# The float32r all-ones operand of the modulation-row sums: how it is declared in SBUF and how the matmuls name it

A Trainium2 kernel in raw Bass, reviewed for correctness before it was run.

## The reference

~~~python
import math
import jax, jax.numpy as jnp
from jax import lax
import numpy as np
D_MODEL = 1024
BATCH = 1
SEQ = 256
DEPTH = 2
CHUNK = 64
N_MIXERS = 2
N_A_LAYERS = (DEPTH + 1) // 2
N_B_LAYERS = DEPTH // 2
EPS = 1e-6
RET_HEADS = 4
RET_QK_DIM = D_MODEL // RET_HEADS
RET_V_DIM = 2 * RET_QK_DIM
RET_V_WIDTH = RET_HEADS * RET_V_DIM
RET_IN_WIDTH = 2 * D_MODEL + 2 * RET_V_WIDTH
ROPE_BASE = 10000.0
SGU_BLOCK = 128
SGU_GROUPS = 8
SGU_FFN = 6 * D_MODEL
SGU_HALF = SGU_FFN // 2
SGU_GROUP_DIM = SGU_HALF // SGU_GROUPS
PEER_HEADS = 8
PEER_NKEYS = 128
PEER_EXPERTS = PEER_NKEYS * PEER_NKEYS
PEER_KEY_DIM = 256
PEER_HALF = PEER_KEY_DIM // 2
PEER_TOPK = 16
PEER_TOKEN_BLOCK = 128
def rmsnorm(x, gain):
    x32 = x.astype(jnp.float32)
    y = x32 * lax.rsqrt(jnp.mean(x32 * x32, axis=-1, keepdims=True) + EPS)
    return (y * gain.astype(jnp.float32)).astype(x.dtype)
def layernorm(x, gain, bias):
    x32 = x.astype(jnp.float32)
    mu = jnp.mean(x32, axis=-1, keepdims=True)
    xc = x32 - mu
    y = xc * lax.rsqrt(jnp.mean(xc * xc, axis=-1, keepdims=True) + EPS)
    return (y * gain.astype(jnp.float32) + bias.astype(jnp.float32)).astype(x.dtype)
def modulate(h, shift, scale):
    return h * (1 + scale[:, None, :]) + shift[:, None, :]
def rotary(x, positions):
    half = x.shape[-1] // 2
    inv_freq = 1.0 / (ROPE_BASE ** (jnp.arange(half, dtype=jnp.float32) / half))
    ang = positions.astype(jnp.float32)[..., None] * inv_freq
    cos = jnp.cos(ang)[:, :, None, :]
    sin = jnp.sin(ang)[:, :, None, :]
    x32 = x.astype(jnp.float32)
    x1, x2 = x32[..., :half], x32[..., half:]
    return jnp.concatenate([x1 * cos - x2 * sin, x1 * sin + x2 * cos], axis=-1)
def retention_mixer(h, positions, w_in, w_out):
    B, S, _ = h.shape
    nc = S // CHUNK
    H, Dk, Dv = RET_HEADS, RET_QK_DIM, RET_V_DIM
    proj = h @ w_in
    q, k, v, g = jnp.split(proj, [D_MODEL, 2 * D_MODEL, 2 * D_MODEL + RET_V_WIDTH], axis=-1)
    q = rotary(q.reshape(B, S, H, Dk), positions)
    k = rotary(k.reshape(B, S, H, Dk), positions) * (Dk ** -0.5)
    v = v.reshape(B, S, H, Dv).astype(jnp.float32)
    log_gamma = jnp.log(1.0 - 2.0 ** (-5.0 - jnp.arange(H, dtype=jnp.float32)))
    idx = jnp.arange(CHUNK, dtype=jnp.float32)
    d_intra = jnp.exp(log_gamma[:, None, None] * jnp.abs(idx[:, None] - idx[None, :]))
    xi = jnp.exp(log_gamma[None, :] * (idx[:, None] + 1.0))
    zeta = jnp.exp(log_gamma[None, :] * (CHUNK - 1.0 - idx[:, None]))
    gamma_chunk = jnp.exp(log_gamma * CHUNK)
    def to_chunks(t):
        return jnp.moveaxis(t.reshape(B, nc, CHUNK, H, t.shape[-1]), 1, 0)
    def step(state, inp):
        qi, ki, vi = inp
        scores = jnp.einsum('bihd,bjhd->bhij', qi, ki) * d_intra[None]
        intra = jnp.einsum('bhij,bjhe->bihe', scores, vi)
        cross = jnp.einsum('bihd,bhde->bihe', qi * xi[None, :, :, None], state)
        state = state * gamma_chunk[None, :, None, None] + jnp.einsum(
            'bjhd,bjhe->bhde', ki * zeta[None, :, :, None], vi)
        return state, intra + cross
    state0 = jnp.zeros((B, H, Dk, Dv), jnp.float32)
    _, y = lax.scan(step, state0, (to_chunks(q), to_chunks(k), to_chunks(v)))
    y = jnp.moveaxis(y, 0, 1).reshape(B, S, H, Dv)
    y = y * lax.rsqrt(jnp.mean(y * y, axis=-1, keepdims=True) + EPS)
    y = y.reshape(B, S, RET_V_WIDTH).astype(h.dtype)
    return (jax.nn.silu(g) * y) @ w_out
def sgu_mixer(h, w_in, b_in, ln_g, ln_b, w_s, b_s, w_out):
    B, S, _ = h.shape
    nb = S // SGU_BLOCK
    z = jax.nn.gelu(h @ w_in + b_in)
    u, v = jnp.split(z, 2, axis=-1)
    v = layernorm(v, ln_g, ln_b)
    pos_chunk = jnp.arange(SGU_BLOCK) // CHUNK
    mask = (pos_chunk[None, :] <= pos_chunk[:, None]).astype(w_s.dtype)
    vb = v.reshape(B, nb, SGU_BLOCK, SGU_GROUPS, SGU_GROUP_DIM)
    s = jnp.einsum('gij,bnjgc->bnigc', w_s * mask[None], vb) + b_s.T[None, None, :, :, None]
    s = s.reshape(B, S, SGU_HALF)
    return (u * s) @ w_out
def peer_ffn(h, w_query, sub_keys, expert_u, expert_v):
    B, S, D = h.shape
    T = B * S
    Hh, K = PEER_HEADS, PEER_TOPK
    ht = h.reshape(T, D)
    q = (ht @ w_query).reshape(T, Hh, 2, PEER_HALF).astype(jnp.float32)
    scores = jnp.einsum('thpd,hpkd->thpk', q, sub_keys.astype(jnp.float32))
    s_top, i_top = lax.top_k(scores, K)
    cand = (s_top[:, :, 0, :, None] + s_top[:, :, 1, None, :]).reshape(T, Hh, K * K)
    cand_idx = (i_top[:, :, 0, :, None] * PEER_NKEYS + i_top[:, :, 1, None, :]).reshape(T, Hh, K * K)
    best, pos = lax.top_k(cand, K)
    expert_idx = jnp.take_along_axis(cand_idx, pos, axis=-1)
    gates = jax.nn.softmax(best, axis=-1).astype(h.dtype)
    nb = T // PEER_TOKEN_BLOCK
    def block(args):
        xb, idx, g = args
        u = expert_u[idx]
        a = jax.nn.gelu(jnp.einsum('tkd,td->tk', u, xb)) * g
        return jnp.einsum('tk,tkd->td', a, expert_v[idx])
    out = lax.map(block, (ht.reshape(nb, PEER_TOKEN_BLOCK, D),
                          expert_idx.reshape(nb, PEER_TOKEN_BLOCK, Hh * K),
                          gates.reshape(nb, PEER_TOKEN_BLOCK, Hh * K)))
    return out.reshape(B, S, D)
def first_inputs(seed: int = 0) -> dict:
    key = jax.random.key(seed)
    ks = jax.random.split(key, 24)
    f32 = jnp.float32
    D = D_MODEL
    def nrm(k, shape, scale):
        return jax.random.normal(k, shape, f32) * scale
    return {
        "x": nrm(ks[0], (BATCH, SEQ, D), 1.0),
        "c": nrm(ks[1], (BATCH, D), 1.0),
        "positions": jnp.broadcast_to(jnp.arange(SEQ, dtype=jnp.int32), (BATCH, SEQ)),
        "norm_mix": 1.0 + nrm(ks[2], (DEPTH, D), 0.05),
        "norm_ffn": 1.0 + nrm(ks[3], (DEPTH, D), 0.05),
        "ada_w": nrm(ks[4], (DEPTH, D, 6 * D), 0.5 * D ** -0.5),
        "ada_b": nrm(ks[5], (DEPTH, 6 * D), 0.02),
        "ret_w_in": nrm(ks[6], (N_A_LAYERS, D, RET_IN_WIDTH), D ** -0.5),
        "ret_w_out": nrm(ks[7], (N_A_LAYERS, RET_V_WIDTH, D), RET_V_WIDTH ** -0.5),
        "sgu_w_in": nrm(ks[8], (N_B_LAYERS, D, SGU_FFN), D ** -0.5),
        "sgu_b_in": nrm(ks[9], (N_B_LAYERS, SGU_FFN), 0.02),
        "sgu_ln_g": 1.0 + nrm(ks[10], (N_B_LAYERS, SGU_HALF), 0.05),
        "sgu_ln_b": nrm(ks[11], (N_B_LAYERS, SGU_HALF), 0.02),
        "sgu_w_s": nrm(ks[12], (N_B_LAYERS, SGU_GROUPS, SGU_BLOCK, SGU_BLOCK), SGU_BLOCK ** -0.5),
        "sgu_b_s": 1.0 + nrm(ks[13], (N_B_LAYERS, SGU_GROUPS, SGU_BLOCK), 0.1),
        "sgu_w_out": nrm(ks[14], (N_B_LAYERS, SGU_HALF, D), SGU_HALF ** -0.5),
        "peer_w_query": nrm(ks[15], (DEPTH, D, PEER_HEADS * PEER_KEY_DIM), D ** -0.5),
        "peer_sub_keys": nrm(ks[16], (DEPTH, PEER_HEADS, 2, PEER_NKEYS, PEER_HALF), PEER_HALF ** -0.5),
        "peer_u": nrm(ks[17], (DEPTH, PEER_EXPERTS, D), D ** -0.5),
        "peer_v": nrm(ks[18], (DEPTH, PEER_EXPERTS, D), 0.5),
        "norm_final": 1.0 + nrm(ks[19], (D,), 0.05),
    }
def first_block(x, c, positions, norm_mix, norm_ffn, ada_w, ada_b, ret_w_in, ret_w_out,
              sgu_w_in, sgu_b_in, sgu_ln_g, sgu_ln_b, sgu_w_s, sgu_b_s, sgu_w_out,
              peer_w_query, peer_sub_keys, peer_u, peer_v, norm_final):
    c_act = jax.nn.silu(c)
    for layer in range(DEPTH):
        mod = c_act @ ada_w[layer] + ada_b[layer]
        sh1, sc1, g1, sh2, sc2, g2 = jnp.split(mod, 6, axis=-1)
        h = modulate(rmsnorm(x, norm_mix[layer]), sh1, sc1)
        j = layer // N_MIXERS
        if layer % N_MIXERS == 0:
            y = retention_mixer(h, positions, ret_w_in[j], ret_w_out[j])
        else:
            y = sgu_mixer(h, sgu_w_in[j], sgu_b_in[j], sgu_ln_g[j], sgu_ln_b[j],
                          sgu_w_s[j], sgu_b_s[j], sgu_w_out[j])
        x = x + g1[:, None, :] * y
        h = modulate(rmsnorm(x, norm_ffn[layer]), sh2, sc2)
        x = x + g2[:, None, :] * peer_ffn(h, peer_w_query[layer], peer_sub_keys[layer],
                                          peer_u[layer], peer_v[layer])
    return rmsnorm(x, norm_final)
DEPTH_2 = 1
MEM_LEN = 256
ATT_WIDTH = D_MODEL // 2
HEAD_DIM = 64
N_ATT_HEADS = ATT_WIDTH // HEAD_DIM
CONV_WIDTH = D_MODEL - ATT_WIDTH
CONV_K = 3
DILATED_PATTERNS = ((128, 1), (512, 4), (2048, 16))
N_MEM_HEADS = 4
MEM_HEAD_DIM = D_MODEL // N_MEM_HEADS
D_FF = 4 * D_MODEL
NORM_EPS = 1e-6
NEG_INF = -1e30
IN_COLS = 3 * ATT_WIDTH + 3 * CONV_WIDTH
def rms_norm(x, g):
    xf = x.astype(jnp.float32)
    y = xf * lax.rsqrt(jnp.mean(xf * xf, axis=-1, keepdims=True) + NORM_EPS)
    return (y * g.astype(jnp.float32)).astype(x.dtype)
def dilated_window_attention(q, k, v, window, dilation):
    b, s, h, e = q.shape
    steps = window // dilation
    span = steps * dilation
    s_pad = -(-s // span) * span
    nb = s_pad // span
    pad = ((0, 0), (0, s_pad - s), (0, 0), (0, 0))
    def blocks(t):
        return jnp.pad(t, pad).reshape(b, nb, steps, dilation, h, e)
    def with_prev(t):
        prev = jnp.pad(t, ((0, 0), (1, 0), (0, 0), (0, 0), (0, 0), (0, 0)))[:, :-1]
        return jnp.concatenate([prev, t], axis=2)
    qb = blocks(q)
    kk = with_prev(blocks(k))
    vv = with_prev(blocks(v))
    scale = 1.0 / math.sqrt(e)
    scores = jnp.einsum('bnqrhe,bnkrhe->bnrhqk', qb, kk).astype(jnp.float32) * scale
    i = jnp.arange(steps)[:, None]
    j = jnp.arange(2 * steps)[None, :]
    band = (j >= i) & (j <= i + steps)
    has_prev = (jnp.arange(nb) > 0)[:, None, None]
    valid = band[None] & (has_prev | (j[None] >= steps))
    scores = jnp.where(valid[None, :, None, None], scores, NEG_INF)
    lse = jax.nn.logsumexp(scores, axis=-1)
    p = jnp.exp(scores - lse[..., None]).astype(v.dtype)
    o = jnp.einsum('bnrhqk,bnkrhe->bnqrhe', p, vv)
    o = o.reshape(b, s_pad, h, e)[:, :s]
    lse = jnp.transpose(lse, (0, 1, 4, 2, 3)).reshape(b, s_pad, h)[:, :s]
    return o, lse
def short_gated_conv(bg, cg, xc, conv_w):
    u = cg * xc
    up = jnp.pad(u, ((0, 0), (CONV_K - 1, 0), (0, 0)))
    s = u.shape[1]
    conv = sum(up[:, tap:tap + s] * conv_w[tap] for tap in range(CONV_K))
    return bg * conv
def hybrid_mixer(h, w_in, conv_w, g_attn_out, g_conv_out, w_out):
    b, s, _ = h.shape
    proj = h @ w_in
    q, k, v, bg, cg, xc = jnp.split(proj, 6, axis=-1)
    q = q.reshape(b, s, N_ATT_HEADS, HEAD_DIM)
    k = k.reshape(b, s, N_ATT_HEADS, HEAD_DIM)
    v = v.reshape(b, s, N_ATT_HEADS, HEAD_DIM)
    outs, lses = [], []
    for window, dilation in DILATED_PATTERNS:
        o, lse = dilated_window_attention(q, k, v, window, dilation)
        outs.append(o)
        lses.append(lse)
    mix_w = jax.nn.softmax(jnp.stack(lses, axis=0), axis=0)
    attn = jnp.einsum('pbsh,pbshe->bshe', mix_w, jnp.stack(outs, axis=0).astype(jnp.float32))
    attn = attn.astype(h.dtype).reshape(b, s, ATT_WIDTH)
    conv = short_gated_conv(bg, cg, xc, conv_w)
    merged = jnp.concatenate([rms_norm(attn, g_attn_out), rms_norm(conv, g_conv_out)], axis=-1)
    return merged @ w_out
def memory_cross_attention(h, mem_n, w_q_mem, w_kv_mem, w_o_mem):
    b, s, _ = h.shape
    q = (h @ w_q_mem).reshape(b, s, N_MEM_HEADS, MEM_HEAD_DIM)
    kv = mem_n @ w_kv_mem
    k, v = jnp.split(kv, 2, axis=-1)
    k = k.reshape(b, MEM_LEN, N_MEM_HEADS, MEM_HEAD_DIM)
    v = v.reshape(b, MEM_LEN, N_MEM_HEADS, MEM_HEAD_DIM)
    scores = jnp.einsum('bshe,bmhe->bhsm', q, k).astype(jnp.float32) / math.sqrt(MEM_HEAD_DIM)
    p = jax.nn.softmax(scores, axis=-1).astype(v.dtype)
    o = jnp.einsum('bhsm,bmhe->bshe', p, v).reshape(b, s, D_MODEL)
    return o @ w_o_mem
def squared_relu_mlp(h, w_up, w_down):
    a = jax.nn.relu(h @ w_up)
    return (a * a) @ w_down
def second_inputs(seed: int = 0) -> dict:
    key = jax.random.key(seed)
    ks = jax.random.split(key, 17)
    f32 = jnp.float32
    def dense(k, fan_in, shape, gain=1.0):
        return jax.random.normal(k, shape, f32) * (gain * fan_in ** -0.5)
    def gain(k, n):
        return 1.0 + 0.02 * jax.random.normal(k, (n,), f32)
    return {
        "x": jax.random.normal(ks[0], (BATCH, SEQ, D_MODEL), f32),
        "mem": jax.random.normal(ks[1], (BATCH, MEM_LEN, D_MODEL), f32),
        "g_mix": gain(ks[2], D_MODEL),
        "w_in": dense(ks[3], D_MODEL, (D_MODEL, IN_COLS)),
        "conv_w": dense(ks[4], CONV_K, (CONV_K, CONV_WIDTH)),
        "g_attn_out": gain(ks[5], ATT_WIDTH),
        "g_conv_out": gain(ks[6], CONV_WIDTH),
        "w_out": dense(ks[7], D_MODEL, (D_MODEL, D_MODEL), 0.5),
        "g_xattn": gain(ks[8], D_MODEL),
        "g_mem": gain(ks[9], D_MODEL),
        "w_q_mem": dense(ks[10], D_MODEL, (D_MODEL, D_MODEL)),
        "w_kv_mem": dense(ks[11], D_MODEL, (D_MODEL, 2 * D_MODEL)),
        "w_o_mem": dense(ks[12], D_MODEL, (D_MODEL, D_MODEL), 0.5),
        "g_mlp": gain(ks[13], D_MODEL),
        "w_up": dense(ks[14], D_MODEL, (D_MODEL, D_FF)),
        "w_down": dense(ks[15], D_FF, (D_FF, D_MODEL), 0.5),
        "g_final": gain(ks[16], D_MODEL),
    }
def second_block(x, mem, g_mix, w_in, conv_w, g_attn_out, g_conv_out, w_out,
              g_xattn, g_mem, w_q_mem, w_kv_mem, w_o_mem,
              g_mlp, w_up, w_down, g_final):
    for _ in range(DEPTH_2):
        x = x + hybrid_mixer(rms_norm(x, g_mix), w_in, conv_w, g_attn_out, g_conv_out, w_out)
        x = x + memory_cross_attention(rms_norm(x, g_xattn), rms_norm(mem, g_mem),
                                       w_q_mem, w_kv_mem, w_o_mem)
        x = x + squared_relu_mlp(rms_norm(x, g_mlp), w_up, w_down)
    return rms_norm(x, g_final)
def setup_inputs(seed=0):
    out = dict(first_inputs(seed))
    for name, value in second_inputs(seed + 1).items():
        if name != "x":
            out[name + "_2"] = value
    return out
def reference(
    x, c, positions, norm_mix, norm_ffn, ada_w, ada_b, ret_w_in, ret_w_out, sgu_w_in, sgu_b_in,
    sgu_ln_g, sgu_ln_b, sgu_w_s, sgu_b_s, sgu_w_out, peer_w_query, peer_sub_keys, peer_u,
    peer_v, norm_final, mem_2, g_mix_2, w_in_2, conv_w_2, g_attn_out_2, g_conv_out_2, w_out_2,
    g_xattn_2, g_mem_2, w_q_mem_2, w_kv_mem_2, w_o_mem_2, g_mlp_2, w_up_2, w_down_2, g_final_2,
):
    x = first_block(
        x, c, positions, norm_mix, norm_ffn, ada_w, ada_b, ret_w_in, ret_w_out, sgu_w_in,
        sgu_b_in, sgu_ln_g, sgu_ln_b, sgu_w_s, sgu_b_s, sgu_w_out, peer_w_query, peer_sub_keys,
        peer_u, peer_v, norm_final,
    )
    return second_block(
        x, mem_2, g_mix_2, w_in_2, conv_w_2, g_attn_out_2, g_conv_out_2, w_out_2, g_xattn_2,
        g_mem_2, w_q_mem_2, w_kv_mem_2, w_o_mem_2, g_mlp_2, w_up_2, w_down_2, g_final_2,
    )
_drawn_inputs = setup_inputs
def setup_inputs(seed=0):
    import zlib
    import numpy as np
    out = dict(_drawn_inputs(seed))
    spreads = {}
    factors = {'sgu_b_in': 4.619,
     'sgu_ln_g': 4.043,
     'sgu_ln_b': 7.774,
     'g_mix_2': 3.757,
     'g_attn_out_2': 8.0,
     'g_conv_out_2': 8.0,
     'g_xattn_2': 8.0,
     'g_mem_2': 8.0,
     'g_mlp_2': 4.993,
     'g_final_2': 2.736}
    for name, (base, spread) in spreads.items():
        noise = np.random.default_rng([zlib.crc32(name.encode()), seed]).standard_normal(out[name].shape)
        drawn = base * np.exp(spread * noise) if base else spread * noise
        out[name] = __import__('jax').numpy.asarray(drawn.astype(out[name].dtype))
    for name, factor in factors.items():
        out[name] = (out[name] * factor).astype(out[name].dtype)
    return out
~~~

## The kernel before

This version passed the check below.

Parts that the change does not touch are left out, as marked.

~~~python
import collections
from contextlib import ExitStack
import numpy as np
import concourse.bass as bass
from concourse import mybir
F32 = mybir.dt.float32
F32R = mybir.dt.float32r
BF16 = mybir.dt.bfloat16
I32 = mybir.dt.int32
U32 = mybir.dt.uint32
ALU = mybir.AluOpType
ACT = mybir.ActivationFunctionType
AX_X = mybir.AxisListType.X
P = 128
D = 1024
S = 256
TT = S // P
KD = D // P
EPS = 1e-6
CHUNK = 64
RET_HEADS = 4
RET_QK = D // RET_HEADS
ROPE_BASE = 10000.0
HALF = 3072
CU = HALF // P
GROUPS = 8
PEER_HEADS = 8
TOPK = 16
NKEYS = 128
EXPERTS = NKEYS * NKEYS
PICKS = PEER_HEADS * TOPK
UNITS = TT * PEER_HEADS
HEADS = 8
HD = 64
MEM_HEADS = 4
NEG = -1e30
LOWEST = -3.0e38
R = 4
RH = 4
BN = 512
BK = 4
ROW_SLOTS = 9
DOTS = 16
DIAGS = 4
STEPS = 16
LEAD = 7
ATT_PAIRS = 4
WS_UNIT = 6
OPEN_AT = 68
KV_UNIT = 4
PIECES = tuple(range(8, 56, 3))
TAKE_AT = {1: 2, 2: 31, 3: 55}
HIGH_AT = {20: 6, 32: 7, 44: 8, 56: 9}
LOW_AT = {5: 4, 12: 5, 21: 6, 33: 7, 45: 8, 57: 9}
EXIT_AT = 170
ROOT_AT = 184
TURN_AT = 200
MEM_AT = (63, 69)
MEM_NORM_AT = 22
TILE_AT = (216, 224)
IN_TERMS = (4, 5, 6, 8, 9, 10)
# ... lines 62 to 64 left out
PI_SAFE = 3.1415925
NORM = {0: 0, 1: 1, 2: 2, 3: 3, 6: 4, 5: 5, 7: 6, 8: 7, 9: 8}
HALF_OF = {1: 1, 3: 2, 9: 3}
BY_HALVES = (7, 8)
ALL = [(t, g) for t in range(TT) for g in range(2)]
# ... lines 70 to 97 left out
MODS = [(0, 1), (0, 0), (1, 0), (1, 1), (0, 2), (0, 3), (0, 4), (0, 5), (1, 2), (1, 3), (1, 4), (1, 5)]
MOD = {name: v for v, name in enumerate(MODS)}
STAGED = (6 * [[("arena", 20480), ("arena", 21504), ("mod", 4), ("mod", 5)]])[2:] + 2 * [[("arena", 20480), ("arena", 21504), ("arena", 17920), ("arena", 18944)]] \
    + 2 * [[("arena", 24576), ("mod", 4), ("mod", 5)]] + [[("arena", 24576), ("mod", 5)], [("arena", 21504), ("arena", 22528), ("arena", 23552)]]
SUMMED = [0, 1, 2, 3, 4, 5, 3, 3, 4, 5]
# ... lines 103 to 111 left out
RET_ADAS = [(0, 0)] + 3 * [(1, 1)] + 6 * [(2, 2)] + [(2, 2), (2, 1)]
RET_LATER = (1, 1, 2, 2, 2, 3)
SUM_AT = {66: 2, 74: 3}
FILL = {2: 4, 5: 7}
# ... lines 116 to 150 left out
def two_blocks(nc, w, out):
    MATS = matrices(w)
    blocks, first_block_of = [], {}
    for name, ap, kt, ns in MATS:
        inner = len(ns) if name == ("w_out",) else 1
        for n in ns:
            first_block_of[name + (n,)] = len(blocks) + (n if inner > 1 else ns.index(n) * (kt // BK))
        places = [(n, kb) for n in ns for kb in k_order(name, kt)]
        for n, kb in sorted(places, key=lambda place: place[1]) if inner > 1 else places:
            blocks.append(ap[n, kb].rearrange("p (k n) -> p k n", k=BK))
    SUM = sums_in_order()
    SMALL = small_in_order()
    pair_of = {name: i % 3 for name, i in SUM.items()}
    for l in range(2):
        first, second, third = (pair_of[("query", l, c)] for c in range(3))
        pair_of |= {("query", l, 2): first, ("query", l, 3): second, ("peer", l, 0): third, ("peer", l, 1): second}
    pair_uses = {name: sum(pair_of[other] == pair_of[name] for other in SUM if SUM[other] < SUM[name]) for name in SUM}
    def block_of(mat, n, step):
        return first_block_of[mat + (n,)] + step * (2 if mat == ("w_out",) else 1)
    ends_sum, mat_ends = {}, {}
    for (name, _, kt, ns) in MATS:
        for n in ns:
            label = name + (n - 6 if name == ("sgu_v",) else n,)
            last = block_of(name, n, kt // BK - 1)
            ends_sum[last] = ("kv", n + 1) if name == ("mem_kv",) else ("sum", SUM[label] + 1)
            mat_ends[name + (n,)] = [last]
    limit = len(blocks)
    kv_first = first_block_of[("mem_kv", 0)]
    query_first = [first_block_of[("query", l, 0)] for l in range(2)]
    paired = {i for l in range(2) for i in range(query_first[l] + 4, query_first[l] + 10)} | set(range(kv_first, kv_first + 10))
    high_at = [i % 2 if i in paired else i % RH for i in range(limit)]
    early = {query_first[l] + 4 + e: R + e for l in range(2) for e in range(2)}
    raw_at, in_ring = [], 0
    for i in range(limit):
        raw_at.append(early[i] if i in early else in_ring % R)
        in_ring += i not in early
    raw_before = [max((j for j in range(i) if raw_at[j] == raw_at[i]), default=None) for i in range(limit)]
    raw_count = [sum(raw_at[j] == raw_at[i] for j in range(i + 1)) for i in range(limit)]
    high_before = [max((j for j in range(i) if high_at[j] == high_at[i]), default=None) for i in range(limit)]
    low_by_pool = [0]
    low_by_dve = [i for i in range(limit) if i not in low_by_pool]
    SLOT, SLOT_BEFORE = pick_slots()
    ADA_AT, ADA_BEFORE = ada_places()
    with ExitStack() as ctx:
        def sb(name, shape, dt=F32):
            return ctx.enter_context(nc.sbuf_tensor(name, shape, dt))
        def sem(name):
            return ctx.enter_context(nc.semaphore(name))
        mod_base = (nc.sbuf_base + 31) // 32 * 32
        mod = sb("mod", [P, 2, 3, D])
        ring_base = (nc.sbuf_base + 31) // 32 * 32
        ring = sb("ring", [P, R, BK, BN])
        arena_base = (nc.sbuf_base + 31) // 32 * 32
        ARENA = 25600
        arena = sb("arena", [P, ARENA])
        ring_low = nc.alloc_sbuf_tensor_at("ring_low", [P, R, BK, BN], F32R, offset=ring_base)
        high_base = (nc.sbuf_base + 31) // 32 * 32
        ring_high = sb("ring_high", [P, RH, BK, BN], F32R)
        spare_base = (nc.sbuf_base + 31) // 32 * 32
        spare = sb("spare", [P, 2, D])
        row_high = nc.alloc_sbuf_tensor_at("row_high", [P, 2, D], F32R, offset=spare_base)
        row_low = nc.alloc_sbuf_tensor_at("row_low", [P, 2, 3, D], F32R, offset=mod_base)
        x = sb("x", [P, TT, D])
        gain_base = (nc.sbuf_base + 31) // 32 * 32
        gain = sb("gain", [P, 2, D])
        ident = sb("ident", [P, P])
        ones = sb("ones", [P, P])
        junk_base = (nc.sbuf_base + 31) // 32 * 32
        junk = sb("junk", [P, D], BF16)
        ss = sb("ss", [P, TT])
        ms = sb("ms", [P, TT])
        eps = sb("eps", [P, 2])
        root = sb("root", [P, TT])
        rstd = sb("rstd", [P, TT])
        hp = [sb("head_even", [P, 8]), sb("head_odd", [P, 8])]
        hs = hp[0]
        col = sb("col", [P, 89])
        first_cols = sb("first_cols", [P, 2, KD])
        def at(name, offset, *shape, dt=F32):
            assert offset + int(np.prod(shape)) <= ARENA, name
            return nc.alloc_sbuf_tensor_at(name, [P, *shape], dt, offset=arena_base + 4 * offset)[:]
        hT_high, hT_low = at("hT_high", 0, KD, S, dt=F32R), at("hT_low", 2048, KD, S, dt=F32R)
        hT = (hT_high, hT_low)
        first_rows = [at(f"first{k}", (8192 + 2048 * k) if k < 7 else 2048, 2, D) for k in range(KD)]
        ada_rows = {a: mod[:, a[1] // 3, a[1] % 3, :] if a[0] == "mod" else at(f"ada{a[1]}", a[1], D) for a in sorted(set(ADA_AT))}
        mod_gain, bias_row = gain[:, 0, :], gain[:, 1, :]
        r_xT, r_full = at("r_xT", 6144, KD, S), at("r_full", 4096, KD, S)
        r_qT, r_kT = at("r_qT", 4096, KD, S), at("r_kT", 6144, KD, S)
        r_ygT = (at("r_yg_high", 4096, 16, S, dt=F32R), at("r_yg_low", 8192, 16, S, dt=F32R))
        r_v, r_h, r_g = at("r_v", 8192, TT, 2048), at("r_h", 4096, TT, D), at("r_g", 12288, TT, 2048)
        r_sT, r_decay = at("r_sT", 16384, RET_HEADS, 384), at("r_decay", 17920, RET_HEADS, 384)
        r_cos, r_sin, r_tmp = at("r_cos", 19456, S), at("r_sin", 19712, S), at("r_tmp", 22528, 2, 512)
        r_turn, r_int = at("r_turn", 23552, S), at("r_int", 23808, S, dt=I32)
        r_pos, r_ang = at("r_pos", 24064, S, dt=I32), at("r_ang", 24320, S)
        early_raw = [at("early_scores", 6144, BK, BN), nc.alloc_sbuf_tensor_at("early_mod", [P, BK, BN], F32, offset=mod_base + 12288)[:]]
        early_low = [at("early_scores_low", 6144, BK, BN, dt=F32R), nc.alloc_sbuf_tensor_at("early_mod_low", [P, BK, BN], F32R, offset=mod_base + 12288)[:]]
        raws = [ring[:, i] for i in range(R)] + early_raw
        raw_lows = [ring_low[:, i] for i in range(R)] + early_low
        p_s, p_qT, p_keysT = at("p_s", 4096, 4, TT, 512), at("p_qT", 18432, 2, 4, S), at("p_keysT", 20480, 16, P)
        arena_rows = [at(f"uv{i}", 8192 + 2048 * i, 2, D) for i in range(6)]
        high_rows = [nc.alloc_sbuf_tensor_at(f"uv_high{i}", [P, 2, D], F32, offset=high_base + 8192 * (2 + i))[:] for i in range(2)]
        uv_rows = arena_rows + high_rows + [spare[:]]
        p_h = nc.alloc_sbuf_tensor_at("p_h", [P, TT, D], F32, offset=gain_base)[:]
        p_tmp = at("p_tmp", 5120, D)
        p_hT = at("p_hT", 17408, KD, P)
        p_row, p_top, p_pos = at("p_row", 22528, 2, NKEYS), at("p_top", 22784, 2, TOPK), at("p_pos", 22816, 2, TOPK, dt=U32)
        p_posf = at("p_posf", 22848, 2, TOPK)
        p_cand, p_best, p_at = at("p_cand", 22880, TOPK, TOPK), at("p_best", 23136, TOPK), at("p_at", 23152, TOPK, dt=U32)
        p_ij, p_ijf, p_eq = at("p_ij", 23168, 2, TOPK, dt=U32), at("p_ijf", 23200, 2, TOPK), at("p_eq", 23232, 2, 256)
        p_i, p_ef, p_d, p_e = (at("p_i", 23744, 2, TOPK), at("p_ef", 23776, TOPK), at("p_d", 23792, TOPK),
                               at("p_e", 23808, TOPK))
        p_idx, p_gate = at("p_idx", 23824, PICKS, dt=I32), at("p_gate", 23952, PICKS)
        p_z, p_dot, p_act, p_w = at("p_z", 24080, 8), at("p_dot", 24088, DOTS), at("p_act", 24104, DOTS), at("p_w", 24120, DOTS)
        p_iota, p_diag = col[:, 49:65], at("p_diag", 24160, DIAGS, P)
        s_u, s_v = at("s_u", 4096, CU, S), at("s_v", 10240, TT, HALF)
        s_us = (at("s_us_high", 4096, CU, S, dt=F32R), at("s_us_low", 10240, TT, CU, P, dt=F32R))
        s_vbias, s_t = at("s_vbias", 16384, HALF), at("s_t", 16384, 12, S)
        s_bs, s_wsT = at("s_bs", 19456, GROUPS, P), at("s_wsT", 20480, GROUPS, P)
        s_lng, s_lnb = at("s_lng", 7168, HALF), at("s_lnb", 21504, HALF)
        s_stats = nc.alloc_sbuf_tensor_at("s_stats", [P, TT, 6, 6], F32, offset=junk_base)[:]
        s_mean = nc.alloc_sbuf_tensor_at("s_mean", [P, TT, 2], F32, offset=junk_base + 4 * 72)[:]
        m_h = nc.alloc_sbuf_tensor_at("m_h", [P, TT, D], F32, offset=mod_base)[:]
        m_kT = nc.alloc_sbuf_tensor_at("m_kT", [P, KD, S], F32, offset=mod_base + 8192)[:]
        m_v = nc.alloc_sbuf_tensor_at("m_v", [P, TT, D], F32, offset=mod_base)[:]
        m_row_gain = nc.alloc_sbuf_tensor_at("m_row_gain", [P, D], F32, offset=mod_base + 8192)[:]
        b_h = at("b_h", 4096, TT, D)
        b_qT, b_kT, b_v = at("b_qT", 4096, 4, S), at("b_kT", 5120, 4, S), at("b_v", 6144, TT, 512)
        b_bgT, b_cgT, b_uT = at("b_bgT", 7168, 4, S), at("b_cgT", 8192, 4, S), at("b_uT", 9216, 4, 258)
        b_cv, b_sq = at("b_cv", 10248, 4, S), at("b_sq", 11272, 4, S)
        b_mT = (at("b_m_high", 12296, KD, S, dt=F32R), at("b_m_low", 14344, KD, S, dt=F32R))
        b_e, b_pT = at("b_e", 16392, 2, 2, 384), (at("b_pT_even", 17928, 2, 384), at("b_pT_odd", 21640, 2, 384))
        b_att, b_mask, b_stat = at("b_att", 18696, TT, 512), at("b_mask", 21256, 384), at("b_stat", 22408, 2, 4, 4)
        b_rs, b_ga, b_cvn = at("b_rs", 20488, S), at("b_ga", 20744, 512), b_sq
# ... lines 284 to 290 left out
        pair = [ctx.enter_context(nc.psum_tensor(f"pair{i}", [P, 2, 512], F32)) for i in range(3)]
        small = [ctx.enter_context(nc.psum_tensor(f"small{i}", [P, 512], F32)) for i in range(2)]
# ... lines 293 to 458 left out
        def _(pool):
# ... lines 460 to 491 left out
            def convolution():
                G = nc.gpsimd
# ... lines 494 to 523 left out
            def split_row(v):
                n = IN_TERMS.index(v)
                high, low = terms_of(v)
                pool.wait_ge(ada_used, (v - 1) * KD)
                if n >= 2:
                    pool.wait_ge(small_ready, SMALL[("mod", IN_TERMS[n - 2], 1)] + 1)
                nc.gpsimd.tensor_copy(high, summed(v)).then_inc(row_raised, 1)
                pool.wait_ge(row_raised, n + 1)
                nc.gpsimd.tensor_tensor(low, summed(v), high.bitcast(F32), ALU.subtract).then_inc(row_split, 1)
            lows(low_by_pool[0:1])
            pool.wait_ge(bias_zero, 1)
# ... lines 535 to 567 left out
        def _(pe):
# ... lines 569 to 583 left out
            def tile_product(acc, mat, n, step, kb, lhs, t, first, last):
                high, low = split(block_of(mat, n, step))
                for k in range(BK):
                    kk = kb * BK + k
                    a_high, a_low = tile_of(lhs[0], kk, t), tile_of(lhs[1], kk, t)
                    for j, (a, b) in enumerate(((a_high, high), (a_high, low), (a_low, high))):
                        mm = nc.tensor.matmul(acc[:, t, :], a, b[:, k, :], start=(first and k == 0 and j == 0),
                                              stop=(last and k == BK - 1 and j == 2))
# ... lines 592 to 599 left out
                    if before:
                        before(order[step])
                    for t in range(TT):
                        mm = tile(step, t)
                    mm.then_inc(sum_ready if step == end else w_used, 1)
                for t in range(TT if apart else 0):
                    for step in range(len(order) - apart, len(order)):
                        if before and t == 0:
                            before(order[step])
                        mm = tile(step, t)
                        if t == TT - 1:
                            mm.then_inc(sum_ready if step == end else w_used, 1)
                    if t == 0:
                        mm.then_inc(half_ready, 1)
            def columns_product(name, mat, n, rhs, kt=KD, before=None, parts=None, during=None, tiles=range(4)):
                parts = range(kt // BK) if parts is None else parts
                if 0 in parts and 0 in tiles:
                    open_sum(name)
                acc = sum_of(name)
                for kb in parts:
                    if before:
                        before(kb)
                    i = first_block_of[mat + (n,)] + kb
                    high, low = split(i)
                    for nt in tiles:
                        if during and kb == parts[0]:
                            during(nt)
                        for k in range(BK):
                            kk = kb * BK + k
                            n_tile = slice(nt * P, (nt + 1) * P)
                            for j, (a, b) in enumerate(((high, rhs[0]), (high, rhs[1]), (low, rhs[0]))):
                                mm = nc.tensor.matmul(acc[:, nt // 2, nt % 2 * S:(nt % 2 + 1) * S], a[:, k, n_tile], b[:, kk, :],
                                                      start=(kk == 0 and nt % 2 == 0 and j == 0), stop=(kk == kt - 1 and j == 2),
                                                      skip_group_check=True)
                    if tiles[-1] == 3:
                        mm.then_inc(sum_ready if kb == kt // BK - 1 else w_used, 1)
            def first_columns_product():
                name = ("ret_in", 0)
                open_sum(name)
                acc = sum_of(name)
                for kb in range(2):
                    i = first_block_of[name] + kb
                    high, low = ring_high[:, high_at[i]], raw_lows[raw_at[i]]
                    for term, (a, b) in enumerate(((high, hT[0]), (high, hT[1]), (low, hT[0]))):
                        if term == 0:
                            pe.wait_ge(w_high, i + 1)
                        elif term == 2:
                            split(i)
                        for k in range(BK):
                            kk = kb * BK + k
                            if term < 2:
                                pe.wait_ge((t_high, first_low)[term], kk + 1)
                            for nt in range(4):
                                n_tile = slice(nt * P, (nt + 1) * P)
                                mm = nc.tensor.matmul(acc[:, nt // 2, nt % 2 * S:(nt % 2 + 1) * S], a[:, k, n_tile], b[:, kk, :],
                                                      start=(kk == 0 and nt % 2 == 0 and term == 0), stop=(kk == KD - 1 and term == 2),
                                                      skip_group_check=True)
                    mm.then_inc(sum_ready if kb else w_used, 1)
            def sum_mod(v):
                if v in IN_TERMS:
                    pe.wait_ge(row_split, IN_TERMS.index(v) + 1)
                    for half in range(2):
                        name, columns = ("mod", v, half), slice(half * 512, (half + 1) * 512)
                        open_small(name)
                        high, low = terms_of(v)
                        nc.tensor.matmul(small_of(name)[:, :], ones[:].bitcast(F32R), high[:, columns], start=True, stop=False)
                        nc.tensor.matmul(small_of(name)[:, :], ones[:].bitcast(F32R), low[:, columns], start=False, stop=True).then_inc(small_ready, 1)
                    return
                pe.wait_ge(ada_used, (v - 1) * KD)
                rows = summed(v)
                for half in range(2):
                    name = ("mod", v, half)
                    open_small(name)
                    nc.tensor.matmul(small_of(name)[:, :], ones[:], rows[:, half * 512:(half + 1) * 512],
                                     start=True, stop=True).then_inc(small_ready, 1)
            def sum_first_columns(v):
                pe.wait_ge(first_used, KD + v)
                name = ("first_mod", v)
                open_small(name)
                for f in range(KD):
                    mm = nc.tensor.matmul(small_of(name)[:, f:f + 1], first_rows[KD - 1][:, 1 - v, f * P:(f + 1) * P], ones[:, 0:1],
                                          start=True, stop=True)
                mm.then_inc(small_ready, 1)
            def keep_running(name, count):
                open_small(name)
                for _ in range(count):
                    nc.tensor.matmul(small_of(name)[:, :].rearrange("p (a b) -> p a b", b=P), ident[:],
                                     ones[:].unsqueeze(1).broadcast_to([P, 4, P]), start=True, stop=True)
            def keep_warm(name, count):
                open_sum(name)
                for _ in range(count):
                    nc.tensor.matmul(sum_of(name)[:, 0, :].rearrange("p (a b) -> p a b", b=P), ident[:],
                                     ones[:].unsqueeze(1).broadcast_to([P, 4, P]), start=True, stop=True)
            def turn_group(n, h, t, g):
                pe.wait_ge(h_ready, h_count(n, t, g))
                name = ("hT", n, t, g)
                open_small(name)
                for k in range(4):
                    mm = nc.tensor.transpose(small_of(name)[:, k * P:(k + 1) * P],
                                             h[:, t, (4 * g + k) * P:(4 * g + k + 1) * P], ident[:])
                mm.then_inc(small_ready, 1)
            def turn_rows(n, h, tiles=range(TT)):
                if TT - 1 in tiles:
                    keep_running(("hT", n, tiles[0], 0), FILL.get(n, 0))
                for t in tiles:
                    for g in range(2):
                        turn_group(n, h, t, g)
            def first_tile(n, name, mat, c, step):
                if step == 0:
                    open_sum(name)
                    for g in range(2):
                        pe.wait_ge(*taken_small(("hT", n, 0, g)))
                tile_product(sum_of(name), mat, c, step, step, hT, 0, step == 0, step == 1)
            def second_tile(n, name, mat, c):
                for step in range(2):
                    pe.wait_ge(*taken_small(("hT", n, 1, step)))
                    tile_product(sum_of(name), mat, c, step, step, hT, 1, step == 0, step == 1).then_inc(sum_ready if step else w_used, 1)
            def turn_late(n, h):
                def do(nt):
                    if nt >= 2:
                        turn_group(n, h, nt - 2, 1)
                return do
            def parts_of_hT(n):
                def wait(kb):
                    for t in range(TT):
                        pe.wait_ge(*taken_small(("hT", n, t, kb)))
                return wait
            def wait_hT(n):
                for t in range(TT):
                    for g in range(2):
                        pe.wait_ge(*taken_small(("hT", n, t, g)))
            def retention():
# ... lines 732 to 747 left out
                def gather_values(h):
# ... lines 749 to 753 left out
                    vh = r_v[:, :, h * 512:(h + 1) * 512]
                    nc.tensor.matmul(acc[:, 0, :], r_sT[:, h, 0:P], vh[:, 0, :], start=True, stop=True)
                    nc.tensor.matmul(acc[:, 1, :], r_sT[:, h, P:S], vh[:, 0, :], start=True, stop=False)
                    nc.tensor.matmul(acc[:, 1, :], r_sT[:, h, S:S + P], vh[:, 1, :], start=False, stop=True)\
                        .then_inc(sum_ready, 1)
                def turn_head(h):
# ... lines 760 to 791 left out
            def peer(l):
# ... lines 793 to 795 left out
                def first_head():
                    name = ("query", l, 1)
                    open_sum(name)
                    for kb in range(2):
                        pe.wait_ge(*taken_small(("hT", n, 0, kb)))
                        pe.wait_ge(w_in[raw_at[first + kb]], 16 * raw_count[first + kb])
                        for nt in range(2):
                            for k in range(BK):
                                mm = nc.tensor.matmul(sum_of(name)[:, 0, nt * P:(nt + 1) * P], raws[raw_at[first + kb]][:, k, nt * P:(nt + 1) * P],
                                                      p_hT[:, kb * BK + k, :], start=(kb == 0 and k == 0 and nt == 0), stop=(kb == 1 and k == BK - 1),
                                                      skip_group_check=True)
                    mm.then_inc(head_ready, 1)
                def head_terms(terms, heads):
                    name = ("query", l, 0)
                    for term in terms:
                        for kb in range(2):
                            high, low = ring_high[:, high_at[first + kb]], raw_lows[raw_at[first + kb]]
                            if term == 0:
                                pe.wait_ge(w_high, first + kb + 1)
                            elif term == 2:
                                split(first + kb)
                            a, b = ((high, hT[0]), (high, hT[1]), (low, hT[0]))[term]
                            for nt in [2 * head + e for head in heads for e in range(2)]:
                                for k in range(BK):
                                    kk = kb * BK + k
                                    n_tile = slice(nt * P, (nt + 1) * P)
                                    mm = nc.tensor.matmul(sum_of(name)[:, nt // 2, nt % 2 * S:(nt % 2 + 1) * S], a[:, k, n_tile], b[:, kk, :],
                                                          start=(term == 0 and kk == 0 and nt % 2 == 0), stop=(term == 2 and kk == KD - 1),
                                                          skip_group_check=True)
                            if term == 2 and heads == (1,) and kb == 0:
                                mm.then_inc(w_used, 1)
                    return mm
                def head_scores(rows, t, heads):
                    for head in heads:
                        for part in range(2):
                            q = 2 * head + part
                            mm = nc.tensor.matmul(rows[:, q * P:(q + 1) * P], p_qT[:, 0, q, t * P:(t + 1) * P],
                                                  p_keysT[:, q, :], start=True, stop=True)
                    return mm
                def scores(c):
                    pe.wait_ge(keys_in, 16 * (l + 1))
                    pe.wait_ge(*taken_sum(("query", l, c)))
                    for t in range(TT):
                        name = ("scores", l, c, t)
                        open_small(name)
                        for q in range(4):
                            mm = nc.tensor.matmul(small_of(name)[:, q * P:(q + 1) * P], p_qT[:, c % 2, q, t * P:(t + 1) * P],
                                                  p_keysT[:, 4 * c + q, :], start=True, stop=True)
                        mm.then_inc(small_ready, 1)
                first_head()
# ... lines 846 to 921 left out
            def memory_block(c, kb):
# ... lines 923 to 927 left out
                acc = pair[kv_pair]
                high, low = split(first_block_of[("mem_kv", c)] + kb)
                for k in range(BK):
                    kk = kb * BK + k
                    if c < 2:
                        for nt in range(4):
                            n_tile = slice(nt * P, (nt + 1) * P)
                            for j, (a, b) in enumerate(((high, hT[0]), (high, hT[1]), (low, hT[0]))):
                                mm = nc.tensor.matmul(acc[:, nt // 2, nt % 2 * S:(nt % 2 + 1) * S], a[:, k, n_tile], b[:, kk, :],
                                                      start=(kk == 0 and nt % 2 == 0 and j == 0), stop=(kk == KD - 1 and j == 2),
                                                      skip_group_check=True)
                    else:
                        for t in range(TT):
                            a_high, a_low = tile_of(hT[0], kk, t), tile_of(hT[1], kk, t)
                            for j, (a, b) in enumerate(((a_high, high), (a_high, low), (a_low, high))):
                                mm = nc.tensor.matmul(acc[:, t, :], a, b[:, k, :], start=(kk == 0 and j == 0),
                                                      stop=(kk == KD - 1 and j == 2))
                mm.then_inc(kv_ready if kb == 1 else w_used, 1)
            def sgu():
# ... lines 947 to 957 left out
                def mix(b):
                    name = ("mixed", b)
                    open_small(name)
                    for q in range(2):
                        f = 2 * b + q
                        for t in range(TT):
                            mm = nc.tensor.matmul(small_of(name)[:, q * S + t * P:q * S + (t + 1) * P],
                                                  s_v[:, t, f * P:(f + 1) * P], s_wsT[:, f // (CU // GROUPS), :],
                                                  start=True, stop=True)
                    mm.then_inc(small_ready, 1)
                def mix_next(kb):
# ... lines 969 to 982 left out
            def hybrid():
                turn_rows(5, b_h, (1,))
                second_tile(5, ("w_in", 2), ("w_in",), 2)
                def att_scores(b):
                    name = ("att", b)
                    open_sum(name)
                    for j in range(2):
                        lo = j * HD
                        for t in range(TT):
                            keys = (t + 1) * P
                            mm = nc.tensor.matmul(sum_of(name)[:, j, t * S:t * S + keys], b_qT[lo:lo + HD, b, t * P:(t + 1) * P],
                                                  b_kT[lo:lo + HD, b, 0:keys], start=True, stop=True)
                    mm.then_inc(sum_ready, 1)
                def att_turn(b):
# ... lines 997 to 999 left out
                def att_out(b):
# ... lines 1001 to 1004 left out
                    for j in range(2):
                        h, pT = 2 * b + j, b_pT[b % 2][:, j, :]
                        o = [small_of(name)[:, (2 * t + j) * HD:(2 * t + j + 1) * HD] for t in range(TT)]
                        vh = b_v[:, :, h * HD:(h + 1) * HD]
                        nc.tensor.matmul(o[0], pT[:, 0:P], vh[:, 0, :], start=True, stop=True)
                        nc.tensor.matmul(o[1], pT[:, P:2 * P], vh[:, 0, :], start=True, stop=False)
                        mm = nc.tensor.matmul(o[1], pT[:, 2 * P:3 * P], vh[:, 1, :], start=False, stop=True)
                    mm.then_inc(small_ready, 1)
                def chunk(c, kb, during=None):
# ... lines 1014 to 1047 left out
                for c in range(2):
# ... lines 1049 to 1052 left out
                    if c == 0:
                        pe.wait_ge(sq_ready, 1)
                        open_small(("conv_sq",))
                        for q in range(4):
                            mm = nc.tensor.matmul(small_of(("conv_sq",))[:, 0:S], ones[:], b_sq[:, q, :], start=(q == 0), stop=(q == 3))
                        mm.then_inc(small_ready, 1)
                pe.wait_ge(mcv_ready, 2)
# ... lines 1060 to 1137 left out
        def _(dve):
            did, settle = own(dve, dve_step)
            chose, chose_before = own(dve, choice_step)
            V = nc.vector
# ... lines 1142 to 1150 left out
            lowered = [0]
            def low_of(dst, high, full, name=None, signal=(dve_step, None)):
                lowered[0] += 1
                dve.wait_ge(t_high, lowered[0])
                did(V.tensor_tensor(dst, full, high.bitcast(F32), ALU.subtract), *(taken_small(name) if name else signal))
            def lows_hT(n, groups=ALL):
                for t, g in groups:
# ... lines 1158 to 1186 left out
            def scale_row(v):
# ... lines 1188 to 1195 left out
                dve.sem_inc(mod_gain_used, 1)
            def norm(n, src, dst, scale, shift=None, shift_mod=None, begun=False):
                settle()
                if n == 6:
# ... lines 1200 to 1532 left out
            def peer(l):
# ... lines 1534 to 1536 left out
                for i in range(UNITS):
# ... lines 1538 to 1540 left out
                    for k in range(TOPK):
# ... lines 1542 to 1556 left out
                        if l == 1 and s == MEM_NORM_AT + 2:
                            norm(6, m_h, m_h, m_row_gain, begun=True)
                        if l == 1 and s - 3 in MEM_AT:
                            t = MEM_AT.index(s - 3)
# ... lines 1561 to 1630 left out
            def us_low(b):
                high = s_us[0][:, 2 * b:2 * b + 2, :].rearrange("p f (t i) -> p t f i", i=P)
                us = s_t[:, 4 + 2 * (b % 2):6 + 2 * (b % 2), :].rearrange("p f (t i) -> p t f i", i=P)
                low_of(s_us[1][:, :, 2 * b:2 * b + 2, :], high, us, signal=(us_done, b + 1))
            def sgu():
                did(V.memset(bias_row, 0.0), bias_zero, 2)
# ... lines 1637 to 1843 left out
            def mlp():
# ... lines 1845 to 1869 left out
                for t in range(TT):
# ... lines 1871 to 1881 left out
                    dve.sem_inc(out_ready, 1)
            did(V.memset(ones[:], 1.0), ones_ready, 1)
            did(V.memset(eps[:], EPS), ones_ready, 2)
            did(V.memset(bias_row, 0.0), bias_zero, 1)
# ... lines 1886 to 1894 left out
        def _(act):
            did, settle = own(act, act_step)
            A = nc.scalar
# ... lines 1898 to 1972 left out
            def take_sum(name, dst, func=ACT.Copy):
                act.wait_ge(sum_ready, SUM[name] + 1)
                did(A.activation(dst, sum_of(name)[:, :, :], func), *taken_sum(name))
            def columns(t):
                return t.rearrange("p (a b) t -> p a (b t)", b=2)
            def take_mod(v):
# ... lines 1979 to 2039 left out
            def peer(l):
# ... lines 2041 to 2044 left out
                def take_query(c):
                    take_sum(("query", l, c), columns(p_qT[:, c % 2]))
                def take_scores(c):
                    for t in range(TT):
# ... lines 2049 to 2068 left out
                for i in range(UNITS):
                    if l == 1 and i - KV_UNIT in (2, 4, 6, 8):
                        c = (i - KV_UNIT) // 2 - 1
                        act.wait_ge(kv_ready, c + 1)
                        dst = columns(m_kT[:, 4 * c:4 * c + 4, :]) if c < 2 else m_v[:, :, (c - 2) * 512:(c - 1) * 512]
                        did(A.activation(dst, pair[kv_pair][:, :, :], ACT.Copy), kv_taken, c + 1)
                    for k in range(TOPK):
# ... lines 2076 to 2161 left out
            def hybrid():
# ... lines 2163 to 2174 left out
                out_first = first_block_of[("w_out", 0)]
                for c, dst in ((2, b_v), (0, columns(b_qT)), (1, columns(b_kT))):
                    highs(block_after(("w_in",), c))
                    take_sum(("w_in", c), dst)
                exponentials(0)
                highs(block_after(("w_in",), 4) - 1)
                exponentials(1)
                take_sum(("w_in", 4), columns(b_cgT))
                highs(block_after(("w_in",), 4))
                take_turned(0)
# ... lines 2185 to 2204 left out
                did(A.activation(root[:], ms[:], ACT.Sqrt), croot_ready, 1)
                take_sum(("w_in", 3), columns(b_bgT))
                for t in range(TT):
                    act.wait_ge(small_ready, SMALL[("att_rows", t)] + 1)
# ... lines 2209 to 2216 left out
            def memory():
                take_hT(7, ((0, 1), (1, 1)))
                def queries(c):
                    take_sum(("q_mem", c), columns(n_qT[:, 4 * c:4 * c + 4, :]))
                def exponentials(h):
                    act.wait_ge(smax_ready, ATT_PAIRS + h + 1)
# ... lines 2223 to 2301 left out
def shape_constants():
# ... lines 2303 to 2318 left out
    return {"ident": np.eye(P, dtype=f), "decay": decay, "att_mask": fold(mask),
            "inv_freq": inv_freq, "iota": np.tile(np.arange(TOPK, dtype=f), (P, 1))}
INPUTS = ["x", "c", "positions", "norm_mix", "norm_ffn", "ada_w", "ada_b", "ret_w_in", "ret_w_out", "sgu_w_in",
# ... lines 2322 to 2325 left out
PACKED = ["ret_w_in", "ret_w_out", "sgu_w_in", "sgu_w_out", "peer_w_query", "w_in_2", "w_out_2", "w_q_mem_2",
# ... lines 2327 to 2331 left out
def kernel(**inputs):
    import concourse.bacc as bacc
    from concourse.bass_utils import run_bass_kernel_spmd
    nc = bacc.Bacc("TRN2", target_bir_lowering=False, num_devices=1, dynamic_dma_scratch_size=8192)
    arrays = {name: np.ascontiguousarray(inputs[name]) for name in INPUTS}
    arrays.update(shape_constants())
# ... lines 2338 to 2348 left out
    w = {name[3:]: nc.dram_tensor(name, a.shape, mybir.dt.from_np(a.dtype), kind="ExternalInput").ap()
         for name, a in arrays.items()}
    out = nc.dram_tensor("out", (1, S, D), F32, kind="ExternalOutput").ap()
# ... lines 2352 to 2354 left out
~~~

## The change

Six modulation vectors (`IN_TERMS`) are summed over partitions by multiplying an all-ones matrix with a high and a low float32r part, accumulated in one PSUM bank. The ones matrix was a float32 tensor read through `bitcast(F32R)`. The change declares a float32r tensor, `exact_ones`, on the bytes of `ones`, and passes it as the stationary operand. The value 1.0 is exact in either format, so nothing needs rounding and the single memset of `ones` still fills the matrix.

~~~diff
--- before.py
+++ after.py
@@ -213,9 +213,11 @@
         x = sb("x", [P, TT, D])
         gain_base = (nc.sbuf_base + 31) // 32 * 32
         gain = sb("gain", [P, 2, D])
         ident = sb("ident", [P, P])
+        ones_base = (nc.sbuf_base + 31) // 32 * 32
         ones = sb("ones", [P, P])
+        exact_ones = nc.alloc_sbuf_tensor_at("exact_ones", [P, P], F32R, offset=ones_base)
         junk_base = (nc.sbuf_base + 31) // 32 * 32
         junk = sb("junk", [P, D], BF16)
         ss = sb("ss", [P, TT])
         ms = sb("ms", [P, TT])
@@ -661,10 +663,10 @@
                     for half in range(2):
                         name, columns = ("mod", v, half), slice(half * 512, (half + 1) * 512)
                         open_small(name)
                         high, low = terms_of(v)
-                        nc.tensor.matmul(small_of(name)[:, :], ones[:].bitcast(F32R), high[:, columns], start=True, stop=False)
-                        nc.tensor.matmul(small_of(name)[:, :], ones[:].bitcast(F32R), low[:, columns], start=False, stop=True).then_inc(small_ready, 1)
+                        nc.tensor.matmul(small_of(name)[:, :], exact_ones[:], high[:, columns], start=True, stop=False)
+                        nc.tensor.matmul(small_of(name)[:, :], exact_ones[:], low[:, columns], start=False, stop=True).then_inc(small_ready, 1)
                     return
                 pe.wait_ge(ada_used, (v - 1) * KD)
                 rows = summed(v)
                 for half in range(2):
~~~

## The check

The check is the build for the chip, then a run in the instruction-level simulator with its race detector on. The run must end, and the outputs must be finite and agree with the reference within bounds. The ways it can end:

A. it passes
B. a data race: two accesses to the same memory (SBUF, PSUM or DRAM) that nothing orders, a PSUM bank conflict among them
C. a semaphore race: a wait that different increments can meet, or an increment or clear that is not ordered with a wait and can change what the wait sees
D. deadlock or hang: instructions wait on each other for ever, whether the build finds the cycle, the simulator stops, or the run times out
E. NaN or inf turns up in an output or on the way
F. wrong values: finite, but they differ from the reference by more than the check allows
G. a read of memory that was never written or still holds another tile's data, or an access out of bounds
H. the build refuses the kernel: no space, an operand or instruction that the hardware rules do not allow, or a check of the builder such as low-precision accumulation
I. the chip stops the program with an error

## The review, before the run

The change adds no instruction, semaphore or wait. It alters the tensor through which 24 matmuls (6 vectors, 2 halves, 2 terms) read their stationary operand. The risk lies in the address, the initialisation, the order after the memset, and what the build thinks of the alias.

**Address.** `ones_base = (nc.sbuf_base + 31) // 32 * 32` is taken directly before `ones = sb("ones", [P, P])`. This is the idiom of `gain_base`/`gain` and `mod_base`/`mod`, whose aliases the passing version already relies on. From `gain_base`, a multiple of 32, `gain` takes 2·1024·4 = 8192 bytes and `ident` takes 512. Thus `ones_base` = `gain_base` + 8704, also a multiple of 32, so rounding moves nothing. If it were off by one tensor, the operand would be `ident` or `junk` and the values would be wrong; the arithmetic excludes that. The start is 4-byte aligned, as the Trainium skill's SBUF page requires of a 4-byte operand.

**Allocator state.** `junk_base` is read after the new `alloc_sbuf_tensor_at`. That call must not move `nc.sbuf_base`. `ring_low` shows that it does not take fresh space or rewind: it is placed at `ring_base` after `arena`, and `high_base` is computed next. Even if the call raised the pointer to the end of the alias, `ones_base` + 512 is the end of `ones`.

**Space.** The large tensors add up to about 220160 bytes per partition, and the small ones to about 700. With the 8192-byte DMA scratch taken from 224 KiB, only a few hundred bytes remain. A fresh 512-byte tensor could overflow, but an alias costs nothing.

**Initialisation.** `did(V.memset(ones[:], 1.0), ones_ready, 1)` writes all 128 columns on all partitions. `exact_ones` is never written under its own name, but memory is physical bytes and the shape [P, P] with 4-byte elements covers the same 512 bytes. No shown line writes `ones` again.

**Order.** PE reads the same bytes at the same program points as before. Whatever PE wait on the memset ordered the `bitcast` read orders this one. A detector working on bytes sees identical accesses; one working on names would see fewer conflicts. `high` and `low` are still guarded by `pe.wait_ge(row_split, IN_TERMS.index(v) + 1)`.

**Counts.** Each half still has one `open_small` and one `then_inc(small_ready, 1)`, on the second matmul. That gives 12 increments over six vectors, as before. No wait changed, so neither a semaphore race nor a deadlock can newly arise.

**PSUM.** `start=True, stop=False` followed by `start=False, stop=True` on the same full bank is unchanged. The first matmul clears the written bits and the second accumulates, as the Trainium skill's PSUM page describes.

**Dtypes and shapes.** Both operands are float32r, as before: `exact_ones` by declaration, `high`/`low` because they view `row_high` and `row_low`. The stationary operand is 128×128 and the moving operand 128×512 into a [P, 512] bank. The other shown uses of `ones` (`keep_running`, `keep_warm`, `sum_first_columns`, the plain `sum_mod` path, `conv_sq`) remain float32, so the memset is not dead.

**Numerics.** 1.0 has a zero mantissa, so any float32r truncation leaves it exact. The products and their order are unchanged.

**Least trusted place.** `exact_ones` has a reader and no writer under its own name. The other aliases examined, such as `ring_low` and `row_low`, are written through their own float32r views. A build check that float32r operands come from a rounding producer, or that each named tensor has a writer, could object. The earlier form is evidence against the first: the same float32 memset fed a float32r read on a single tensor and was accepted. Nothing shown suggests the second, and the simulator's written-tracking follows memory rather than names.

Chances: A 90%, B 1%, C 0.5%, D 0.5%, E 0.5%, F 1%, G 2%, H 4%, I 0.5%.

Forecast: A.

## The result

The version read memory that it had not written, or went out of bounds.

~~~text
RuntimeError: Attempt to read data for sbuf tensor exact_ones_52 (id: 18) accessed memory that's potentially conflicting with
  - ones (line 196, 
~~~

## The repair

A later version passed the same check. Against the failing version:

~~~diff
--- before.py
+++ after.py
@@ -208,21 +208,20 @@
         ring_high = sb("ring_high", [P, RH, BK, BN], F32R)
         spare_base = (nc.sbuf_base + 31) // 32 * 32
         spare = sb("spare", [P, 2, D])
         row_high = nc.alloc_sbuf_tensor_at("row_high", [P, 2, D], F32R, offset=spare_base)
         row_low = nc.alloc_sbuf_tensor_at("row_low", [P, 2, 3, D], F32R, offset=mod_base)
         x = sb("x", [P, TT, D])
         gain_base = (nc.sbuf_base + 31) // 32 * 32
         gain = sb("gain", [P, 2, D])
         ident = sb("ident", [P, P])
-        ones_base = (nc.sbuf_base + 31) // 32 * 32
-        ones = sb("ones", [P, P])
-        exact_ones = nc.alloc_sbuf_tensor_at("exact_ones", [P, P], F32R, offset=ones_base)
+        exact_ones = sb("exact_ones", [P, P], F32R)
+        ones = exact_ones[:].bitcast(F32)
         junk_base = (nc.sbuf_base + 31) // 32 * 32
         junk = sb("junk", [P, D], BF16)
         ss = sb("ss", [P, TT])
         ms = sb("ms", [P, TT])
         eps = sb("eps", [P, 2])
         root = sb("root", [P, TT])
         rstd = sb("rstd", [P, TT])
         hp = [sb("head_even", [P, 8]), sb("head_odd", [P, 8])]
         hs = hp[0]
~~~

## Why

**The fault.** Two tensor handles now stand on the same 512 bytes per partition, and the float32r reads go through a handle that the memset does not write:

- `ones = sb("ones", [P, P])` is the handle that gets written, by `did(V.memset(ones[:], 1.0), ones_ready, 1)`.
- `exact_ones = nc.alloc_sbuf_tensor_at("exact_ones", [P, P], F32R, offset=ones_base)` is the handle that the two matmul lines in the `IN_TERMS` branch of `sum_mod` read, through `exact_ones[:]`.

No printed line writes `exact_ones`.

**How the message comes about.** The memset puts 1.0 into the bytes under the name `ones`. Later PE reaches the `IN_TERMS` branch of `sum_mod` and reads the same bytes under the name `exact_ones`. The simulator finds data that belongs to another tensor. It stops with "Attempt to read data for sbuf tensor exact_ones_52 (id: 18) accessed memory that's potentially conflicting with", and names `ones`.

The tool therefore keeps a record of which tensor the written bytes belong to. A test on bytes alone would have found them written.

**Why overlap alone is not the trigger.** The version before the change passed with `ring_low` on the bytes of `ring`, and with `row_high` on those of `spare`. Where the printed code shows both the write and the read of a float32r part, both go through one handle. `split_row` writes `high` and then subtracts `high.bitcast(F32)`, which is the same handle under another dtype. The old matmul line did likewise: `ones[:].bitcast(F32R)` changed the dtype and kept the tensor. The change replaced a dtype view of one tensor with a second tensor.

**The repair.** Two lines remove the fault:

- `exact_ones = sb("exact_ones", [P, P], F32R)` makes the float32r tensor the only allocation.
- `ones = exact_ones[:].bitcast(F32)` makes `ones` a float32 view of it.

The memset line need not change. `ones[:]` now resolves to `exact_ones`, so writer and reader share a tensor. The float32 readers such as `keep_running` and `sum_first_columns` read the same tensor through the view.

The removal of `ones_base` only tidies up, since nothing needs the offset any more. The matmul lines are not in the repair; they still read `exact_ones[:]`.

**Cure or silence.** The size, the dtype width and the written value are unchanged, so the repair does not alter the data. It corrects whom the bytes belong to in the tool's record. It also leaves one tensor where a tool that follows names would have seen two unrelated ones.

**Not settled.** The message is cut off after "line 196,", so the rest of its list is not known. Counted from the printed diff headers, `ones = sb("ones", [P, P])` is line 218 and line 196 is `return ctx.enter_context(nc.sbuf_tensor(name, shape, dt))` in `sb`, the helper that allocates `ones`; the message thus appears to name `ones` by its allocation. The exact rule of the record, whether by last writer or otherwise, is inferred from which aliases passed. Going back to `ones[:].bitcast(F32R)` would also remove the fault; that form passed before the change.

## On a chip

Only the checker objects, as far as the evidence goes: the Trainium skill's SBUF page describes an operand as one start address with steps and counts, and the memset writes the very bytes that the matmuls read, in a word format where 1.0 is exact. The order of memset and matmul is the one of the version that passed. No run on a chip is shown.

## The review in hindsight

The review named the right place, "`exact_ones` has a reader and no writer under its own name", and set out the contrast with `ring_low` and `row_low`. It then dismissed it with "the simulator's written-tracking follows memory rather than names", which no line of code or tool text supported. The same assumption stands earlier: "but memory is physical bytes".

The code gave a reason for doubt. `split_row` writes `high` and reads it back as `high.bitcast(F32)`, and `low_of` also reads its `high` through `high.bitcast(F32)`, so in these helpers a change of dtype on live data stays on one handle. The removed line `ones[:].bitcast(F32R)` followed that habit as well.

The review used the earlier form's acceptance against a check for a rounding producer, and the result does not contradict that. Its words "on a single tensor" also named what the change gave up, which bore on its second objection. G got 2% where the review's own finding called for much more.

Its arithmetic on address, space and counts was not contradicted by the result.

## What to carry to other kernels

When a change places a second tensor on the bytes of a first, list for each handle who writes it and who reads it. A handle that is read but never written under its own name can be refused by the simulator even though the bytes hold the right values. To read live data in another dtype without this refusal by the simulator, take a `bitcast` view of the tensor that was written, or declare one tensor and derive the other name from it as a view; check as well that the stored bits mean the intended values in the other dtype, as 1.0 does here. Aliases that pass elsewhere in a kernel prove little unless they are used in the same way, so check that they too are read without a write of their own.
